# A change to a kernel

A Trainium2 kernel in raw Bass. Each change is traced through the code before it is run; then its result is given, and at the end why.

## The inputs

From the reference program:

~~~python
D_MODEL = 1024
BATCH = 1
SEQ = 256
DEPTH = 2
REL_BUCKETS = 32
REL_MAX_EXACT = 16
REL_MAX_DIST = 128
ATTN_HEADS = 8
GLA_HEADS = 4
GLA_DK = 64
GLA_DV = 128
GLA_RANK = 16
GLA_TAU = 16.0
GLA_CHUNK = 64
SWA_HEADS = ATTN_HEADS
SWA_KV_HEADS = 2
SWA_DH = 64
SWA_WINDOW = 128
MOBA_HEADS = ATTN_HEADS
MOBA_KV_HEADS = 2
MOBA_DH = 128
MOBA_BLOCK = 256
MOBA_TOPK = 3
MOBA_Q_CHUNK = 32
EPS = 1e-6
A_WIDTH = GLA_HEADS * GLA_DV
B_WIDTH = SWA_HEADS * SWA_DH
C_WIDTH = MOBA_HEADS * MOBA_DH
EVEN_WIDTH = A_WIDTH + B_WIDTH
EVEN_SPLITS = (GLA_HEADS * GLA_DK, GLA_HEADS * GLA_DK, A_WIDTH, GLA_RANK, A_WIDTH,
               B_WIDTH, SWA_KV_HEADS * SWA_DH, SWA_KV_HEADS * SWA_DH, B_WIDTH)
EVEN_COLS = 2832
ODD_SPLITS = (C_WIDTH, MOBA_KV_HEADS * MOBA_DH, MOBA_KV_HEADS * MOBA_DH, C_WIDTH)
ODD_COLS = 2560
N_EVEN = (DEPTH + 1) // 2
N_ODD = DEPTH // 2
PLE_DIM = 256
N_EVEN_2 = (DEPTH + 1) // 2
N_ODD_2 = DEPTH // 2
DA_HEADS = 4
DA_HEAD_DIM = 64
ROPE_THETA = 500000.0
def setup_inputs(seed=0):
    out = dict(first_inputs(seed))
    for name, value in second_inputs(seed + 1).items():
        if name != "x":
            out[name + "_2"] = value
    for name, value in third_inputs(seed + 2).items():
        if name != "x":
            out[name + "_3"] = value
    return out
def setup_inputs(seed=0):
    import zlib
    import numpy as np
    out = dict(_drawn_inputs(seed))
    spreads = {}
    factors = {'c_ln_b_2': 2.748,
     'attn_norm_g_3': 2.7,
     'mla_q_norm_g_3': 8.0,
     'mla_kv_norm_g_3': 8.0,
     'ffn_norm_g_3': 4.087,
     'final_norm_g_3': 2.979}
    for name, (base, spread) in spreads.items():
        noise = np.random.default_rng([zlib.crc32(name.encode()), seed]).standard_normal(out[name].shape)
        drawn = base * np.exp(spread * noise) if base else spread * noise
        out[name] = jnp.asarray(drawn.astype(out[name].dtype))
    for name, factor in factors.items():
        out[name] = (out[name] * factor).astype(out[name].dtype)
    return out
~~~

## The kernel

This version passes the check below. Parts that the changes do not touch are left out, as marked.

~~~python
import concourse.bass as bass
from concourse import mybir
F32 = mybir.dt.float32
F32R = mybir.dt.float32r
I32 = mybir.dt.int32
U32 = mybir.dt.uint32
ALU = mybir.AluOpType
ACT = mybir.ActivationFunctionType
AX_X = mybir.AxisListType.X
ENG = mybir.EngineType
ds = bass.ds
P = 128
D = 1024
KT = D // P
SEQ = 256
NT = SEQ // P
META = 16
KEYS3 = META + SEQ
CHUNK = 2048
CW = CHUNK // KT
# ... lines 21 to 23 left out
FF = 2816
FG = FF // (2 * P)
NEXP = 8
# ... lines 27 to 37 left out
SUMMED = (NEXP - 2, NEXP - 1)
MOE_PRODUCTS = 2 + 2 * (NEXP - 1) + 4
# ... lines 40 to 45 left out
    at, table = 0, {}
# ... lines 47 to 60 left out
class Prog:
    def __init__(self, e, step):
        self.e, self.own = e, step
        self.sent, self.passed = {}, {}
# ... lines 65 to 67 left out
        other.sent, other.passed = dict(self.sent), dict(self.passed)
        other.chunk, other.again = self.chunk, AHEAD + MOE_CHUNKS
        return other
    def tell(self, ins, sem):
        ins.then_inc(sem, 1)
        self.sent[sem.num] = self.sent.get(sem.num, 0) + 1
    def told(self, sem):
        return sem, self.sent[sem.num]
    def next(self, sem, by=1):
        self.passed[sem.num] = self.passed.get(sem.num, 0) + by
        return sem, self.passed[sem.num]
    def step(self, ins):
        self.tell(ins, self.own)
    def join(self):
        self.e.wait_ge(*self.told(self.own))
def last_layer(X):
    return 1 + NEXP + (NEXP if X.again else 0)
class Flow:
    def __init__(self, nc, name):
# ... lines 87 to 89 left out
        self.high_made, self.split, self.used = sem("high_made"), sem("split"), sem("used")
        self.silu, self.acted, self.act_turned = sem("silu"), sem("acted"), sem("act_turned")
        self.act_high, self.act_low = sem("act_high"), sem("act_low")
        self.chosen, self.product, self.part_high, self.part_low = (
            sem("chosen"), sem("product_made"), sem("part_high"), sem("part_low"))
# ... lines 95 to 114 left out
        self.high = buf("high", [P, RING, CHUNK], F32R)
        self.low = buf("low", [P, RING, CHUNK], F32R)
# ... lines 117 to 121 left out
        self.xT = (buf("xT_high", [P, KT, KEYS3], F32R), buf("xT_low", [P, KT, KEYS3], F32R))
# ... lines 123 to 133 left out
        self.ps = nc.alloc_psum_tensor("ps", [P, 8, 512], F32)
# ... lines 135 to 140 left out
        self.main = Flow(nc, "chunk")
# ... lines 142 to 145 left out
        at, width = CONSTS[name]
# ... lines 147 to 150 left out
        at, width = COLS[name]
        return self.cols[:, at:at + width]
    def row(self, name):
        at, width = ROWS[name]
# ... lines 155 to 172 left out
        for half in range(2):
# ... lines 174 to 190 left out
def split_high(A, k, flow, c, i=0, halves=(0, 1)):
    slot = c % RING
    for half in halves:
        cols = slice(half * HALF, (half + 1) * HALF)
        A.e.wait_ge(flow.landed[slot][half], i * 16 + (c // RING + 1) * 16)
        if half == 0 and (type(i) is not int or c >= RING):
            A.e.wait_ge(flow.used, i * RING + (c + 1 - RING))
        A.e.copy(k.high[:, slot, cols], k.ring[:, slot, cols]).then_inc(flow.high_made, 1)
def split_low(V, k, flow, c, i=0, halves=(0, 1)):
    slot = c % RING
    for half in halves:
# ... lines 202 to 205 left out
def wait_split(T, flow, c, i=0):
    T.e.wait_ge(flow.split, i * (2 * RING) + (2 * c + 2))
def weights(k, c, lo, n):
    slot = c % RING
    return k.high[:, slot, lo:lo + n], k.low[:, slot, lo:lo + n]
def times(T, out, x, w, start, stop, **more):
# ... lines 212 to 217 stand in the diff
def split_low_next(V, k, c, halves=(0, 1)):
    if c < k.n_chunks + V.again:
# ... lines 220 to 223 left out
def turn_pe(T, k, src, tiles, k_tiles, freed="parts_low", at=0):
# ... lines 225 to 229 left out
        for n, kt in enumerate(ks):
# ... lines 231 to 239 left out
        at = 8 * ("first", "third").index(gain) + kt
        return k.both_gains[:, at:at + 1]
    return 1.0 if gain is None else k.col(gain, kt)
def turn_act(A, k, tiles, k_tiles, high, gain=None, at=0, k0=0):
# ... lines 244 to 246 left out
        for n, kt in enumerate(ks):
# ... lines 248 to 251 left out
def turn_dve(V, k, tiles, k_tiles, dst, gain=None, at=0, k0=0):
    width = sum(tiles)
    high, low = dst
    for b, ks in enumerate(turn_banks(tiles, k_tiles)):
        V.e.wait_ge(*V.next(k.s["parts_high"]))
        for n, kt in enumerate(ks):
# ... lines 258 to 261 left out
def parts_made(T, k):
    T.e.wait_ge(k.s["parts_low"], T.passed[k.s["parts_low"].num])
def preload(A, k, func):
    A.e.activation(k.small[0:1, 218:219], k.small[0:1, 216:217], func)
def newton(V, k, out, var, scratch, done=None):
# ... lines 267 to 286 left out
def banks_free(T, sem):
    T.e.wait_ge(sem, T.passed[sem.num])
def turn_columns(T, k, b, t):
    for n in range(2):
        kt = 2 * b + n
        ins = T.e.transpose(k.ps[:, 4 + b, (n * NT + t) * P:(n * NT + t + 1) * P], k.h[:, t, kt * P:(kt + 1) * P],
                            k.const("ident"))
    return ins
def turn_pair(T, k, b, turned="turned"):
    turn_columns(T, k, b, 0)
    T.tell(turn_columns(T, k, b, 1), k.s[turned])
def turn_first(T, k, turned="turned"):
    turn_pair(T, k, 0, turned)
    turn_pair(T, k, 1, turned)
def turn_last(T, k, t, turned="turned"):
    for b in (2, 3):
        ins = turn_columns(T, k, b, t)
        if t == NT - 1:
            T.tell(ins, k.s[turned])
def turn_first_dve(V, k, gain):
    turn_dve(V, k, TWO, 4, k.xT, gain, at=4)
def turn_last_dve(V, k, gain):
    turn_dve(V, k, TWO, 4, tuple(part[:, 4:8, :] for part in k.xT), gain, at=6, k0=4)
def first_products(T, k, sem, bank):
# ... lines 311 to 321 stand in the diff
        turn_last(T, k, 0)
        turn_last(T, k, 1)
    else:
# ... lines 325 to 341 stand in the diff
    T.chunk += 1
def first_pairs_pe(T, k, tiles):
    c = T.chunk
# ... lines 345 to 360 stand in the diff
            x = (high[:, kt, SEQ:KEYS3], low[:, kt, SEQ:KEYS3])
            ins = times(T, k.ps[0:META, 2, 0:CW], x, weights(k, c, kt * CW, CW), kt == 0, kt == KT - 1)
    T.tell(ins, k.main.used)
# ... lines 364 to 367 left out
        ins = A.e.activation(k.work[:, SCR + t * 512:SCR + (t + 1) * 512], k.h[:, t, cols], ACT.Square,
                             accum_out=squares_of(k, 0)[:, 2 * half + t:2 * half + t + 1])
# ... lines 370 to 382 left out
def deferred_act(A, k, gain, sem, first, last, twice=False, start=False):
    turn_act(A, k, TWO, 4, k.xT[0], gain, at=4)
    if start:
        split_high(A, k, k.main, A.chunk)
    A.e.wait_ge(sem, A.passed.get(sem.num, 0) + first)
# ... lines 388 to 414 left out
def scale_twice_dve(V, k, ahead=None):
# ... lines 416 to 418 left out
        ins = V.e.tensor_tensor(gained[:, t, :], k.h[:, t, :], k.wide[:, 0, :], ALU.mult)
# ... lines 420 to 434 left out
    V.e.wait_ge(*V.told(k.s["gained"]))
# ... lines 436 to 438 left out
    at = WIDE_ROWS.index(name)
# ... lines 440 to 461 left out
    for kt in range(KT):
        ins = T.e.transpose(k.ps[:, 7, kt * META:(kt + 1) * META], meta_of(k)[:, kt * P:(kt + 1) * P],
                            k.const("ident", META)[:, 0:META])
    T.tell(ins, k.s["meta_turned"])
def meta_parts_dve(V, k):
    scaled_rows = k.work[:, 6144 + D:6144 + D + KT * META].rearrange("p (k m) -> p k m", k=KT)
    high, low = (part[:, :, SEQ:KEYS3] for part in k.xT)
# ... lines 469 to 478 left out
    def __init__(self, k, c0, u0, n, i=0):
        par = n % 2
        self.n, self.i, self.e, self.first, self.last = n, i, n // FG, n % FG == 0, n % FG == FG - 1
        self.up = (c0 + 3 * n - 1 if n else c0, c0 + 3 * n if n else c0 + 1)
# ... lines 483 to 485 left out
        self.bank, self.turned = k.ps[:, 4 + par, :], k.ps[:, 6 + par, 0:2 * P]
        self.act = k.area(SWI, 2, 2 * P)[:, par, :]
        self.silu = k.area(SWI + 512, 2, 2 * P)[:, par, :]
        self.parts = tuple(part[:, 2 * P * par:2 * P * (par + 1)] for part in k.smallT)
# ... lines 490 to 504 left out
def dense_pe(T, k, u):
    high, low = k.xT
    flow, c0 = k.main, T.chunk
    acts = hidden_of(k)[2]
    sem, parts = k.s["added"], k.s["parts_low"]
    def products(f, c, m, kts):
        for kt in kts:
            ins = times(T, k.ps[:, 4 + f, m * SEQ:(m + 1) * SEQ], weights(k, c, kt * CW + m * P, P),
# ... lines 513 to 532 stand in the diff
        for m in range(2):
            ins = products(f, c, m, range(KT))
        ins.then_inc(flow.used, 1)
    def sums(f, t, half, c, start=False, stop=False):
        return times(T, k.ps[:, 2 * t + half, :], tuple(part[:, f, t * P:(t + 1) * P] for part in acts),
# ... lines 538 to 544 left out
    def turn_round(i, start=False):
# ... lines 546 to 549 left out
        down(1, c0 + 3, i, start).then_inc(flow.used, 1)
# ... lines 551 to 557 left out
        ins = T.e.matmul(k.ps[:, 6, t * P:(t + 1) * P], k.const("tril")[:, P - 1:P].to_broadcast([P, P]),
                         scale_rows(k)[1][:, t, :], start=True, stop=True)
    T.tell(ins, k.s["scale_spread"])
    products(1, c0 + 1, 1, range(KT)).then_inc(flow.used, 1)
# ... lines 562 to 571 left out
    down(1, c - 1, i, False).then_inc(flow.used, 1)
# ... lines 573 to 578 left out
        T.tell(sums(1, t, 0, c, stop=True), k.s["ffn_made"])
    sums(0, 0, 1, c)
    T.tell(sums(1, 0, 1, c, stop=True), k.s["ffn_made"])
# ... lines 582 to 586 left out
    sums(1, 1, 1, c, stop=True).then_inc(flow.used, 1)
    T.chunk += FFN_CHUNKS
    T.next(k.s["ffn_added"], 2)
def skip_split(A, k, flow, c, i=0):
    if type(i) is not int or c < k.n_chunks + A.again:
        split_high(A, k, flow, c, i)
def skip_split_low(V, k, flow, c, i=0):
    if type(i) is not int or c < k.n_chunks + V.again:
        split_low(V, k, flow, c, i)
def dense_act(A, k, u):
    flow, c0 = k.main, A.chunk
    places, sums, (high, low) = hidden_of(k)
# ... lines 599 to 601 left out
    def parts(f, i, last=False):
# ... lines 603 to 605 left out
        else:
            A.e.wait_ge(flow.used, i * RING + (c0 + 1 + last))
        A.e.copy(high[:, f, :], places[:, f, :]).then_inc(flow.act_high, 1)
# ... lines 609 to 625 left out
def dense_dve(V, k, u):
    flow, c0 = k.main, V.chunk
    places, sums, (high, low) = hidden_of(k)
    spread, diagonal = scale_rows(k)
    def scale(f, i, c):
        V.e.wait_ge(flow.used, i * RING + c + 1)
# ... lines 632 to 635 left out
    def parts(f, i):
        V.e.wait_ge(flow.act_high, i * 2 + (units_signalled(u) + f + 1))
        V.e.tensor_tensor(low[:, f, :], places[:, f, :], high[:, f, :].bitcast(F32), ALU.subtract).then_inc(
            flow.act_low, 1)
    V.e.wait_ge(*V.told(k.s["scaled"]))
    for t in range(NT):
        ins = V.e.tensor_scalar(diagonal[:, t, :], k.const("ident"), scale_of(k)[:, t:t + 1], None, ALU.mult)
# ... lines 643 to 666 left out
def dense_out_dve(V, k, t, half):
    if t and half:
        V.e.wait_ge(k.main.used, V.chunk)
# ... lines 670 to 674 left out
def heads_made(T, k):
    for name in ("heads_v", "heads_a"):
        if T.passed.get(k.s[name].num):
            T.e.wait_ge(k.s[name], T.passed[k.s[name].num])
# ... lines 679 to 686 left out
def attended(T, k):
    T.e.wait_ge(k.s["outed"], T.passed[k.s["outed"].num])
def wait_product(X, k, n, n_all, made):
    if n < n_all - 1:
        X.e.wait_ge(*X.next(made))
    else:
        X.e.wait_ge(k.main.used, X.chunk + 1)
# ... lines 694 to 734 left out
class Steps:
# ... lines 736 to 741 left out
        self.at, self.all = (0, keys[0]), sum(keys)
# ... lines 743 to 762 left out
    def got(self, k, h):
        bank, at = self.outs[h % 2]
        return k.ps[:, bank, at:at + NT * self.dv]
def step_pe(T, k, a, s):
# ... lines 767 to 794 left out
    if 0 <= h < a.heads:
        bank, at = a.prob[h % 2]
# ... lines 797 to 818 left out
        ins = A.e.activation(L, L, ACT.Exp, bias=nmax[:, s, t:t + 1], accum_out=total[:, s, t:t + 1])
    A.tell(ins, k.s["soft"])
def spread_act(A, k, a, s):
# ... lines 822 to 824 left out
    bank, at = a.prob[h % 2]
# ... lines 826 to 828 left out
    ins = A.e.copy(k.probT[:, h % 2, 0:3, :].rearrange("p b w -> p (b w)"), k.ps[:, bank, at:at + 3 * P])
    if a.meta:
        ins = A.e.copy(k.probM[0:META, h % 2, :, :].rearrange("p b w -> p (b w)"), a.meta_rows(k))
# ... lines 832 to 834 left out
def mask_dve(V, k, a, s):
# ... lines 836 to 843 left out
    V.e.wait_ge(*V.told(k.s["masked_l"]))
# ... lines 845 to 847 left out
        ins = V.e.tensor_reduce(nmax[:, s, t:t + 1], a.row_of(k, s, t), AX_X, ALU.max, negate=True)
# ... lines 849 to 862 left out
        ins = V.e.tensor_tensor(a.out(h), got, total[:, h, :].unsqueeze(2).to_broadcast([P, NT, a.dv]), ALU.mult)
# ... lines 864 to 876 left out
def set_up_sync(k):
# ... lines 878 to 887 left out
        for half in range(2):
# ... lines 889 to 891 left out
    sp.dma_start(e.up, a["gla_up"]).then_inc(s["params"], 16)
# ... lines 893 to 919 left out
        ins = T.e.matmul(k.ps[0:8, 6 + kind, 0:BIAS], k.small[0:33, 192:200], bucket[:, kind, 0:BIAS],
                         start=True, stop=True)
# ... lines 922 to 942 left out
def chunk_pe(T, k, m, tiles, after=None, within=None, bank=None):
    c = T.chunk
    high, low = k.xT
# ... lines 946 to 950 left out
    for t, rows in enumerate(tiles):
        out = k.ps[0:rows, m % 2 if bank is None else bank, t * CW:(t + 1) * CW] if t < NT else k.ps[0:rows, 2, 0:CW]
        if t == NT and m:
            T.e.wait_ge(k.s["evac"], T.passed[k.s["evac"].num] + 1)
        for kt in range(KT):
# ... lines 956 to 964 left out
def evac_act(A, k, dst, m, func=None, at=None, r=None, bank=None):
    A.e.wait_ge(k.main.used, A.chunk + 1)
    got = k.ps[:, m % 2 if bank is None else bank, :].rearrange("p (t w) -> p t w", t=NT)
    at = m * CW if at is None else at
    if r is None:
        ins = A.e.activation(dst[:, :, at:at + CW], got, func or ACT.Copy)
    else:
        for t in range(NT):
# ... lines 973 to 989 stand in the diff
            T.chunk += 1
    if n == 7 and part == 1:
        T.next(k.s["added"], 3)
def half_dve(V, k, n):
# ... lines 994 to 996 left out
    else:
# ... lines 998 to 1008 stand in the diff
    else:
        turn_first(T, k)
        T.next(k.s["parts_low"], 2)
    for part in range(2):
        half_pe(T, k, 7, part)
# ... lines 1014 to 1051 left out
        self.up, self.downT = k.work[0:16, 4608:4864], k.work[0:16, 4864:5120]
# ... lines 1053 to 1087 left out
    for kt in range(KT):
        w = tuple(part[:, kt, :] for part in g.down_parts)
        ins = times(T, k.ps[0:16, 2, 0:SEQ], w, (k.xT[0][:, kt, 0:SEQ], k.xT[1][:, kt, 0:SEQ]), kt == 0, kt == KT - 1)
# ... lines 1091 to 1094 left out
        ins = T.e.matmul(k.ps[:, 3, t * 256:(t + 1) * 256], g.downT[:, t * P:(t + 1) * P], g.up, start=True, stop=True)
# ... lines 1096 to 1101 left out
        for pair in range(2):
# ... lines 1103 to 1135 left out
def even_pe(T, k):
# ... lines 1137 to 1169 left out
    def after10(t):
        if t == 0:
            T.e.wait_ge(*T.next(k.s["copied"]))
            T.e.wait_ge(k.s["evac"], T.passed[k.s["evac"].num] + 1)
# ... lines 1174 to 1180 left out
    jobs.pe(T, k, range(2, 3))
    T.e.wait_ge(*T.next(k.s["gla_done"]))
# ... lines 1183 to 1191 stand in the diff
    half_pe(T, k, 3, 0)
# ... lines 1193 to 1199 stand in the diff
    a, r = g.swa(k), scale_of(k)
    split_high_next(A, k, 2)
    scaled(A, k)
    evac_act(A, k, g.pr, 0, r=r)
# ... lines 1204 to 1210 left out
    A.step(A.e.activation(g.t1, g.t1, ACT.Exp, scale=-1.0))
    A.join()
    A.tell(A.e.activation(g.t1, g.t1, ACT.Ln, bias=1.0), s["logged"])
    evac_act(A, k, g.pr, 1, r=r)
# ... lines 1215 to 1217 left out
    evac_act(A, k, g.pr, 2, r=r)
# ... lines 1219 to 1221 left out
    A.e.activation(g.t2, g.b, ACT.Exp, scale=-1.0)
# ... lines 1223 to 1226 left out
    evac_act(A, k, g.pr, 3, r=r)
# ... lines 1228 to 1230 left out
    evac_act(A, k, g.pr, 4, ACT.Silu, r=r)
    split_high_next(A, k, 7)
    evac_act(A, k, g.pr, 5, ACT.Silu, r=r)
    split_high_next(A, k, 8)
    evac_act(A, k, g.pr, 6, ACT.Silu, r=r)
    A.e.wait_ge(*A.next(s["gla_made"]))
    for b in range(2):
        ins = A.e.copy(k.mix[:, :, 0:512].rearrange("p t (h u e) -> p t h u e", h=2, u=2)[:, :, :, b, :],
                       k.ps[:, 4 + b, :].rearrange("p (h t e) -> p t h e", h=2, t=NT))
    A.tell(ins, s["copied"])
    split_high_next(A, k, 9)
    evac_act(A, k, g.pr, 7, ACT.Silu, r=r)
# ... lines 1243 to 1245 left out
    evac_act(A, k, g.pr, 8, r=r)
    split_high_next(A, k, 11)
    evac_act(A, k, g.pr, 9, r=r)
    jobs_act(A, k, g.swa_jobs, SWA_BANKS, range(2))
    split_high_next(A, k, 12)
    evac_act(A, k, g.pr, 10, r=r)
    jobs_act(A, k, g.swa_jobs, SWA_BANKS, range(2, 3))
    turn_act(A, k, TWO, 4, k.xT[0], at=1)
# ... lines 1254 to 1266 left out
def even_dve(V, k):
    g, ps, s = Even(k), k.ps, k.s
# ... lines 1269 to 1274 left out
        ins = V.e.scalar_tensor_tensor(g.t2[:, t, :], g.z[:, t, :], scale_of(k)[:, t:t + 1], g.b_up, ALU.mult, ALU.add)
# ... lines 1276 to 1296 left out
    V.e.wait_ge(*V.told(s["cleared"]))
    mask = k.const("tri").bitcast(U32).unsqueeze(1).to_broadcast([P, NT, P])
    for h in range(4):
        ins = V.e.copy_predicated(g.attT[:, h], mask, g.out(k, h).rearrange("p (t c) -> p t c", t=NT))
# ... lines 1301 to 1305 left out
        for pair in range(2):
# ... lines 1307 to 1359 left out
def odd_pe(T, k):
# ... lines 1361 to 1387 left out
    T.e.wait_ge(k.s["outed"], T.passed[k.s["outed"].num] + 1)
# ... lines 1389 to 1398 left out
    half_pe(T, k, 2, 0)
    half_pe(T, k, 2, 1)
    step_pe(T, k, a, 9)
    half_pe(T, k, 3, 0)
# ... lines 1403 to 1409 stand in the diff
    a = o.steps(k)
# ... lines 1411 to 1618 left out
def mixer_pe(T, k):
# ... lines 1620 to 1635 left out
    T.e.wait_ge(k.s["evac"], T.passed[k.s["evac"].num] + 1)
# ... lines 1637 to 1643 left out
    chunk_pe(T, k, 11, TWO)
    T.e.wait_ge(*T.next(k.s["mixed"]))
# ... lines 1646 to 1657 stand in the diff
    zT, bT, cT = conv_of(k)
    c0, r = A.chunk, scale_of(k)
# ... lines 1660 to 1690 left out
def mixer_dve(V, k):
# ... lines 1692 to 1718 left out
    V.e.wait_ge(*V.told(k.s["outed"]))
# ... lines 1720 to 1763 left out
def ple_gate_pe(T, k, m):
    c = T.chunk
    high, low = k.xT
# ... lines 1767 to 1773 left out
def ple_last_gate_pe(T, k):
    c = T.chunk
    high, low = k.xT
# ... lines 1777 to 1799 left out
def ple_pe(T, k, sem):
    p_tm, pT, gate, tmp = ple_of(k)
    T.tell(first_products(T, k, sem, 0), k.main.used)
# ... lines 1803 to 1813 left out
def ple_act(A, k, gain, twice=False):
    p_tm, pT, gate, tmp = ple_of(k)
    c0 = A.chunk
    def sigmoid(m):
        A.e.wait_ge(k.main.used, A.chunk + 1)
# ... lines 1819 to 1823 left out
    def pair(b):
# ... lines 1825 to 1840 left out
    added = A.passed.get(k.s["prod_out"].num, 0)
    A.e.wait_ge(k.s["prod_out"], added + 2)
# ... lines 1843 to 1854 left out
def ple_dve(V, k, gain):
# ... lines 1856 to 1858 left out
    def out(n):
# ... lines 1860 to 1863 left out
        else:
            V.e.wait_ge(k.main.used, c0 + 3)
# ... lines 1866 to 1869 left out
    def pair(b):
        V.e.wait_ge(*V.next(k.s["parts_high"]))
# ... lines 1872 to 1896 left out
def spatial_pe(T, k):
# ... lines 1898 to 1913 left out
            meta_pe(T, k)
# ... lines 1915 to 1928 stand in the diff
    mu, var, r = k.small[:, 0:2], k.small[:, 4:6], k.small[:, 8:10]
    c0 = A.chunk
    def evac(n):
        evac_act(A, k, z, n, ACT.Gelu, (n + 4) % 8 * CW, scale_of(k))
# ... lines 1933 to 1946 left out
    A.e.wait_ge(*A.told(k.s["evac"]))
# ... lines 1948 to 1966 left out
def spatial_dve(V, k):
# ... lines 1968 to 1980 left out
    V.e.wait_ge(*V.told(k.s["centred"]))
# ... lines 1982 to 1997 left out
    def groups(pair):
        V.e.wait_ge(*V.next(k.s["gated_mm"]))
        V.e.wait_ge(k.s["evac"], evac + 5 + pair)
# ... lines 2001 to 2044 left out
def router_operand_act(A, k, half):
    xs = Route(k).xs
    A.e.wait_ge(k.s["heads_turned"], A.next(k.s["heads_turned"], 2)[1] - 1)
# ... lines 2048 to 2052 left out
def router_operand_dve(V, k, half):
    xs = Route(k).xs
    V.e.wait_ge(*V.next(k.s["heads_turned"], 2))
# ... lines 2056 to 2060 left out
def route_pe(T, k):
    r, ps, s = Route(k), k.ps, k.s
    def scores(kts):
        for t in range(NT):
            for kt in kts:
                ins = T.e.matmul(ps[:, 3, t * 8:(t + 1) * 8], r.xs[:, kt, t * P:(t + 1) * P], r.rw[:, kt, :],
                                 start=(t == 0 and kt == 0), stop=(kt == KT - 1), skip_group_check=True)
# ... lines 2068 to 2079 stand in the diff
    T.e.wait_ge(*T.next(s["chosen_made"]))
    T.e.matmul(ps[:, 0, 0:16], k.const("upto"), r.chosen.rearrange("p t e -> p (t e)"), start=True, stop=True)
    T.tell(T.e.matmul(ps[:, 0, 8:16], r.ones, r.chosen[:, 0, :], start=False, stop=True, skip_group_check=True),
           s["counted"])
    T.e.matmul(ps[:, 1, 0:8], r.ones, r.chosen[:, 0, :], start=True, stop=False)
    T.tell(T.e.matmul(ps[:, 1, 0:8], r.ones, r.chosen[:, 1, :], start=False, stop=True), s["counted"])
    T.e.wait_ge(*T.next(s["normed"]))
def route_act(A, k):
# ... lines 2088 to 2090 left out
    A.e.wait_ge(s["added"], A.passed[s["added"].num] + 6)
    A.step(square_act(A, k, 0))
    preload(A, k, ACT.Sqrt)
    router_operand_act(A, k, 1)
    A.e.wait_ge(*A.next(s["added"], 8))
# ... lines 2096 to 2106 stand in the diff
    r, ps, s, sm = Route(k), k.ps, k.s, k.small
    experts = k.const("experts")
    V.e.memset(r.ones, 1.0)
    V.step(V.e.memset(r.place, 0.0))
# ... lines 2111 to 2132 left out
    V.tell(V.e.tensor_tensor(d, d, scale_of(k), ALU.mult), s["diff"])
    V.e.wait_ge(*V.next(s["counted"]))
# ... lines 2135 to 2143 stand in the diff
                                            r.place[:, t, 0:NEXP], ALU.is_equal, ALU.mult))
    V.join()
# ... lines 2146 to 2166 left out
    for t in range(NT):
        V.step(V.e.tensor_scalar(r.gates[:, t, :], experts, r.idf[:, t, 0:1], rr[:, t:t + 1], ALU.is_equal, ALU.mult))
        V.step(V.e.tensor_scalar(r.pick[:, t, :], experts, r.idf[:, t, 1:2], e1[:, t:t + 1], ALU.is_equal, ALU.mult))
        V.join()
        V.step(V.e.tensor_tensor(r.gates[:, t, :], r.gates[:, t, :], r.pick[:, t, :], ALU.add))
# ... lines 2172 to 2178 stand in the diff
        self.sel, self.spread = k.area(1024, NT, P), k.spread
        self.weighted = k.area(4096, NEXP * NT, P)
        self.chosen = self.weighted
# ... lines 2182 to 2191 left out
def slot_tokens(k, u):
    return tuple(part[:, :, u * SLOTS:(u + 1) * SLOTS] for part in k.xT)
def by_half(rows, half):
    return rows[:, 4 * half:4 * half + 4, :]
def out_parts(k, e, half):
    return tuple(by_half(part, half) for part in slot_tokens(k, e % 2))
# ... lines 2198 to 2203 left out
def moe_pe(T, k, flow, c0, u0, read=None):
# ... lines 2205 to 2225 left out
    def up(g, j, turned=None):
        c = g.up[j]
        wait_split(T, flow, c, g.i)
        x = slot_tokens(k, g.e % 2)
        for n in range(KT // 2):
            if n == 2 and turned is not None:
                turn(turned)
# ... lines 2233 to 2238 stand in the diff
            ins = T.e.transpose(g.turned[:, f * P:(f + 1) * P], g.act[:, f * P:(f + 1) * P], ident)
        ins.then_inc(flow.act_turned, 1)
    def down(g, c, i, last=False):
# ... lines 2242 to 2246 left out
        for f, half in order:
            ins = times(T, ps[:, 2 * (g.e % 2) + half, :], tuple(part[:, f * P:(f + 1) * P] for part in g.parts),
                        weights(k, c, f * D + half * 512, 512), g.first and f == 0, g.last and f == 1,
                        skip_group_check=True)
            if last and (f, half) == (1, 0):
                T.tell(ins, flow.half_down)
        ins.then_inc(flow.used, 1)
# ... lines 2254 to 2266 left out
    def one(g):
        before = Round(k, c0, u0, g.n - 1, g.i)
        if g.first:
            T.e.wait_ge(*T.next(flow.part_low, 2))
# ... lines 2271 to 2280 left out
    else:
        T.e.wait_ge(*T.next(flow.chosen))
        gather(2, 0)
        gather(3, 1)
    more = None
    if read is not None:
        T.e.wait_ge(*T.next(k.s["routed"]))
# ... lines 2288 to 2307 stand in the diff
def moe_act(A, k, flow, c0, u0, read=None):
    m, ps, more = Moe(k), k.ps, None
    def high(u, bank, n):
        A.e.wait_ge(*A.next(flow.product))
# ... lines 2312 to 2315 left out
    def gates(n):
        A.e.wait_ge(*A.next(flow.w_turned))
        if n > SUMMED[0]:
            A.e.wait_ge(*A.told(flow.gates_made))
# ... lines 2320 to 2324 left out
    def silu(g):
        A.e.wait_ge(flow.used, g.i * RING + (g.up[1] + 1))
        A.e.activation(g.silu, g.hidden[:, 0, :], ACT.Silu).then_inc(flow.silu, 1)
    def parts(g):
        A.e.wait_ge(flow.act_turned, g.count())
        A.e.copy(g.parts[0], g.turned).then_inc(flow.act_high, 1)
    def keep(e, n):
        A.e.wait_ge(flow.used, c0 + 3 * n + 2)
        A.tell(A.e.copy(m.out(e), ps[:, 2 * (e % 2):2 * (e % 2) + 2, :].rearrange("p b w -> p (b w)")), flow.kept)
    def beside(e, r):
# ... lines 2335 to 2339 left out
        if e == NEXP - 1 and r == NEXP + 2:
            A.e.wait_ge(*A.told(flow.gates_made))
# ... lines 2342 to 2360 left out
    if read is not None:
        A.e.wait_ge(*A.next(k.s["routed"]))
        more = read()
# ... lines 2364 to 2371 left out
    A.e.wait_ge(flow.used, c0 + MOE_CHUNKS)
    rows(SUMMED[1], out_sums(k, SUMMED[1]), 1)
    return more
def moe_dve(V, k, flow, c0, u0, gates, place, read=None):
    m, ps, more = Moe(k), k.ps, None
# ... lines 2377 to 2384 left out
    def low(u, bank, n):
        V.e.wait_ge(*V.next(flow.part_high))
# ... lines 2387 to 2391 left out
    def rows(e, src):
        for half in range(2):
            high, low_part = out_parts(k, e, half)
            V.e.wait_ge(*V.next(flow.part_high))
# ... lines 2396 to 2425 left out
    def parts(g):
        V.e.wait_ge(flow.act_high, g.count())
        V.e.tensor_tensor(g.parts[1], g.turned, g.parts[0].bitcast(F32), ALU.subtract).then_inc(flow.act_low, 1)
# ... lines 2429 to 2459 left out
    if read is not None:
        V.e.wait_ge(*V.told(k.s["routed"]))
        more = read()
# ... lines 2463 to 2470 left out
def moe_add_dve(V, k, turn):
    for half in range(2):
        cols = slice(half * 512, (half + 1) * 512)
        for t in range(NT):
            V.e.wait_ge(k.main.product, turn * MOE_PRODUCTS + MOE_PRODUCTS - 4 + 2 * half + t + 1)
# ... lines 2476 to 2479 left out
def moe_again_pe(T, k):
    T.e.wait_ge(*T.next(k.main.moe_added, 4))
    ident = k.const("ident")
    T.e.transpose(k.ps[:, 4, 0:P], ident, ident).then_inc(k.main.used, AHEAD)
# ... lines 2484 to 2520 left out
def block2_pe(T, k):
# ... lines 2522 to 2526 left out
    more = moe_pe(T, k, k.main, T.chunk, 1, lambda: overflow(k, ENG.PE))
    T.chunk += MOE_CHUNKS
    return more
def block2_act(A, k):
# ... lines 2531 to 2539 left out
    more = moe_act(A, k, k.main, A.chunk, 1, lambda: overflow(k, ENG.Activation))
    A.chunk += MOE_CHUNKS
    return more
def block2_dve(V, k):
# ... lines 2544 to 2558 left out
    more = moe_dve(V, k, k.main, V.chunk, 1, r.gates, r.place, lambda: overflow(k, ENG.DVE))
# ... lines 2560 to 2617 left out
def evac3_act(A, k, b3, m, mat=None, width=CW):
    A.e.wait_ge(k.main.used, A.chunk + 1)
# ... lines 2620 to 2644 left out
def index_dve(V, k, b3, heads):
    for h in heads:
        V.e.wait_ge(*V.next(k.s["relu_made"]))
        if h:
            V.e.wait_ge(*V.told(k.s["idx_added"]))
# ... lines 2650 to 2659 left out
def choose_dve(V, k, b3, s):
    at = (0, b3.keys[0])
    if s == 0:
        V.join()
        V.e.wait_ge(*V.told(k.s["idx_added"]))
# ... lines 2665 to 2685 left out
def small_norm_act(A, k, b3):
    ss, r = k.small[:, 12:17], k.small[:, 20:25]
    preload(A, k, ACT.Sqrt)
    A.e.wait_ge(*A.told(k.s["evac"]))
# ... lines 2690 to 2710 left out
def ukv_pe(T, k, b3):
# ... lines 2712 to 2718 left out
    T.e.wait_ge(k.s["evac"], T.passed[k.s["evac"].num] + 2)
    for n in range(2):
        x = tuple(part[:, 0, 2 * P:KEYS3] for part in b3.ckvT)
        ins = times(T, meta_kv(k, n), x, weights(k, c, n * 512, 512), True, True)
    T.tell(ins, k.main.used)
    T.chunk += 1
def meta_kv(k, n):
    return k.ps[0:META, (7, 2)[n], :]
# ... lines 2727 to 2738 stand in the diff
        T.next(k.s["small_out"], 3)
def between_pe(T, k, b3, mla, dsa):
    c, evac = T.chunk, k.s["evac"]
    high, low = k.xT
    def products(t, rows, kts):
        out = k.ps[0:rows, 1, t * CW:(t + 1) * CW] if t < NT else k.ps[0:rows, 2, 0:CW]
        for kt in kts:
            x = (high[:, kt, t * P:t * P + rows], low[:, kt, t * P:t * P + rows])
            ins = times(T, out, x, weights(k, c, kt * CW, CW), kt == 0, kt == KT - 1)
        return ins
# ... lines 2749 to 2754 left out
    T.e.wait_ge(k.s["masked_l"], T.passed[k.s["masked_l"].num] + len(mla.score))
# ... lines 2756 to 2770 left out
def block3_pe(T, k):
# ... lines 2772 to 2783 left out
    T.e.wait_ge(*T.next(k.s["small_out"], 4))
    T.e.wait_ge(*T.next(k.s["index_roped"]))
# ... lines 2786 to 2792 stand in the diff
    for rows, src in ((META, b3.meta_rows[:, 160:224]), (P, b3.pr[:, 0, 160:224]), (P, b3.pr[:, 1, 160:224])):
        ins = T.e.transpose(k.ps[0:64, INDEX_JOB_BANKS[0], at:at + P], src, k.const("ident"))
# ... lines 2795 to 2801 left out
    def after5(t):
# ... lines 2803 to 2805 left out
        if t == 1:
            T.e.wait_ge(*T.next(k.s["mla_roped"]))
            T.e.wait_ge(k.s["small_out"], T.passed[k.s["small_out"].num])
            mla_jobs.pe(T, k, range(6))
        if t == 2:
            mla_jobs.pe(T, k, range(6, 12))
            T.e.wait_ge(k.s["relu_made"], T.passed[k.s["relu_made"].num])
# ... lines 2813 to 2829 left out
    for n in range(4):
        for part in range(2):
            if (n, part) == (2, 0):
                banks_free(T, k.s["evac"])
            if (n, part) != (3, 1):
                half_pe(T, k, n, part)
            step_pe(T, k, dsa, 2 + 2 * n + part)
# ... lines 2837 to 2843 stand in the diff
    b3 = Third(k)
# ... lines 2845 to 2866 left out
    A.e.wait_ge(k.main.used, A.chunk + 1)
# ... lines 2868 to 2921 left out
    A.e.wait_ge(k.main.used, A.chunk + 1)
# ... lines 2923 to 3026 left out
def gathers_pool(G, k, turn):
    m, flow, r, first = Moe(k), k.main, Route(k), 1 - turn
    product = turn * MOE_PRODUCTS
# ... lines 3030 to 3070 left out
def experts_pool(G, k):
    scatter_pool(G, k)
    G.e.wait_ge(*G.next(k.s["routed"]))
    more = overflow(k, ENG.Pool)
# ... lines 3075 to 3108 left out
def tensor_program(k):
    T = Prog(k.nc.tensor, None)
    block1_pe(T, k)
    more = block2_pe(T, k)
# ... lines 3113 to 3120 left out
def scalar_program(k):
# ... lines 3122 to 3124 left out
    more = block2_act(A, k)
# ... lines 3126 to 3133 left out
def vector_program(k):
# ... lines 3135 to 3137 left out
    more = block2_dve(V, k)
# ... lines 3139 to 3154 left out
def sync_program(k):
# ... lines 3156 to 3159 left out
    more = overflow(k, ENG.SP)
# ... lines 3161 to 3217 left out
def weight_stream(w):
# ... lines 3219 to 3229 left out
    def swiglu(w1, w3, w2):
        e = w1.shape[0]
        up = np.empty((e, FF // P, P, KT, 2, P), w1.dtype)
        up[:, :, :, :, 0] = w1.reshape(e, KT, P, FF // P, P).transpose(0, 3, 2, 1, 4)
        up[:, :, :, :, 1] = w3.reshape(e, KT, P, FF // P, P).transpose(0, 3, 2, 1, 4)
        up = up.reshape(e * FG, 2, P, CHUNK)
        down = w2.reshape(e * FG, 2, P, D).transpose(0, 2, 1, 3).reshape(e * FG, P, CHUNK)
        up, down = up.reshape(e, FG, 2, P, CHUNK), down.reshape(e, FG, P, CHUNK)
# ... lines 3238 to 3244 left out
    def experts(w1, w3, w2):
        n = NEXP * FG
        up = np.empty((NEXP, FG, 2, P, KT // 2, 2, 2 * P), w1.dtype)
        for m, a in enumerate((w1, w3)):
            up[..., m, :] = a.reshape(NEXP, 2, KT // 2, P, FG, 2 * P).transpose(0, 4, 1, 3, 2, 5)
        up = up.reshape(n, 2, P, CHUNK)
# ... lines 3251 to 3272 left out
    parts = [
# ... lines 3274 to 3283 left out
def small_arrays(w):
# ... lines 3285 to 3302 left out
    up, b_up = w["gla_w_up"][0], w["gla_b_up"][0][None]
# ... lines 3304 to 3313 left out
def host_arrays(inputs):
    import numpy as np
    w = {name: np.asarray(a) for name, a in inputs.items()}
    parts = weight_stream(w)
# ... lines 3318 to 3332 left out
~~~

## The check

Each version is built for the chip and then run in the instruction-level simulator with its race detector on. The run must end, and the outputs must be finite and agree with the reference within bounds. A version can fail by a data race, a semaphore race, a deadlock, NaN or inf, wrong values, a read of memory that it has not written, or a refusal by the build. The simulator fills memory that was never written with NaN and refuses most reads of bytes that still belong to an earlier tile. The race detector takes semaphore waits and drains, with what follows from them, as order. Queue order serves between TensorE's matmuls and transposes, except in the row-tile case below; on another engine it does not order a compute instruction's write after an earlier compute instruction's read, whatever the distance. It also counts as data races, when nothing orders them, two engines on one PSUM bank and 32-partition quadrant, reads included; two matmuls from different row tiles of one tiling mode into one bank and quadrant; and two Pool instructions in which different Q7 cores both read or both write the same 16 partitions, the cores being counted from each operand's start partition. A wait on an engine's compute instruction covers its earlier compute instructions. Most reads of SBUF or PSUM bytes last written under another tensor's name are refused, padding included.

## Change 1, to the kernel above

~~~diff
--- before.py
+++ after.py
@@ -212,6 +212,15 @@
     T.e.matmul(out, x[0], w[0], start=start, stop=False, **more)
     T.e.matmul(out, x[0], w[1], start=False, stop=False, **more)
     return T.e.matmul(out, x[1], w[0], start=False, stop=stop, **more)
+def high_times(T, out, x, w, start, **more):
+    T.e.matmul(out, x[0], w[0], start=start, stop=False, **more)
+    T.e.matmul(out, x[0], w[1], start=False, stop=False, **more)
+def low_times(T, out, x, w, stop, **more):
+    return T.e.matmul(out, x[1], w[0], start=False, stop=stop, **more)
+def wait_high(T, k, short=0):
+    T.e.wait_ge(k.s["parts_high"], T.passed[k.s["parts_low"].num] - short)
+def wait_low(T, k, short=0):
+    T.e.wait_ge(k.s["parts_low"], T.passed[k.s["parts_low"].num] - short)
 def split_high_next(A, k, c, halves=(0, 1)):
     if c < k.n_chunks + A.again:
         split_high(A, k, k.main, c, 0, halves)
@@ -311,11 +320,15 @@
     c = T.chunk
     high, low = k.xT
     parts = k.s["parts_low"]
-    def products(t, kts):
+    def terms(t, kt):
+        x = (high[:, kt, t * P:(t + 1) * P], low[:, kt, t * P:(t + 1) * P])
+        return T, k.ps[:, bank, t * CW:(t + 1) * CW], x, weights(k, c, kt * CW, CW)
+    def high_products(t, kts):
         for kt in kts:
-            x = (high[:, kt, t * P:(t + 1) * P], low[:, kt, t * P:(t + 1) * P])
-            ins = times(T, k.ps[:, bank, t * CW:(t + 1) * CW], x, weights(k, c, kt * CW, CW), t == 0 and kt == 0,
-                        kt == KT - 1, skip_group_check=True)
+            high_times(*terms(t, kt), t == 0 and kt == 0, skip_group_check=True)
+    def low_products(t, kts):
+        for kt in kts:
+            ins = low_times(*terms(t, kt), kt == KT - 1, skip_group_check=True)
         return ins
     if sem is None:
         T.e.wait_ge(k.s["x_last"], 16)
@@ -325,17 +338,26 @@
         T.e.wait_ge(sem, T.passed[sem.num] - 1)
         turn_last(T, k, 0)
     T.e.wait_ge(k.main.split, 2 * c + 1)
-    T.e.wait_ge(parts, T.passed[parts.num])
-    products(0, range(4))
+    wait_high(T, k, 1)
+    high_products(0, range(2))
+    wait_high(T, k)
+    high_products(0, range(2, 4))
+    wait_low(T, k)
+    low_products(0, range(4))
     if sem is not None:
         T.e.wait_ge(sem, T.passed[sem.num])
         turn_last(T, k, 1)
-    products(1, range(4))
+    high_products(1, range(4))
+    low_products(1, range(4))
     wait_split(T, k.main, c)
     for b in range(2):
-        T.e.wait_ge(*T.next(parts))
+        T.next(parts)
+        wait_high(T, k)
         for t in range(NT):
-            ins = products(t, range(4 + 2 * b, 6 + 2 * b))
+            high_products(t, range(4 + 2 * b, 6 + 2 * b))
+        wait_low(T, k)
+        for t in range(NT):
+            ins = low_products(t, range(4 + 2 * b, 6 + 2 * b))
     return ins
 def first_chunk_pe(T, k):
     T.tell(first_products(T, k, k.s["added"], 0), k.main.used)
@@ -345,16 +367,22 @@
     high, low = k.xT
     wait_split(T, k.main, c)
     T.e.wait_ge(k.s["evac"], T.next(k.s["evac"], N_OUT)[1] - 1)
+    def terms(t, kt):
+        x = (high[:, kt, t * P:(t + 1) * P], low[:, kt, t * P:(t + 1) * P])
+        return T, k.ps[:, 0, t * CW:(t + 1) * CW], x, weights(k, c, kt * CW, CW)
     for b in range(4):
-        T.e.wait_ge(*T.next(k.s["parts_low"]))
+        T.next(k.s["parts_low"])
+        wait_high(T, k)
         for t in range(NT):
             if (b, t) == (1, 1):
                 T.e.wait_ge(*T.next(k.s["prod_out"]))
                 turn_pair(T, k, 3)
             for kt in (2 * b, 2 * b + 1):
-                x = (high[:, kt, t * P:(t + 1) * P], low[:, kt, t * P:(t + 1) * P])
-                ins = times(T, k.ps[:, 0, t * CW:(t + 1) * CW], x, weights(k, c, kt * CW, CW), t == 0 and kt == 0,
-                            kt == KT - 1, skip_group_check=True)
+                high_times(*terms(t, kt), t == 0 and kt == 0, skip_group_check=True)
+        wait_low(T, k)
+        for t in range(NT):
+            for kt in (2 * b, 2 * b + 1):
+                ins = low_times(*terms(t, kt), kt == KT - 1, skip_group_check=True)
     if len(tiles) > NT:
         T.e.wait_ge(*T.next(k.s["meta_parts"]))
         for kt in range(KT):
@@ -513,20 +541,38 @@
                         (high[:, kt, 0:SEQ], low[:, kt, 0:SEQ]), m == 0 and kt == 0, kt == KT - 1,
                         skip_group_check=True)
         return ins
+    def high_products(m, kts):
+        for kt in kts:
+            out, w = k.ps[:, 4, m * SEQ:(m + 1) * SEQ], weights(k, c0, kt * CW + m * P, P)
+            T.e.matmul(out, w[0], high[:, kt, 0:SEQ], start=(m == 0 and kt == 0), stop=False, skip_group_check=True)
+            T.e.matmul(out, w[1], high[:, kt, 0:SEQ], start=False, stop=False, skip_group_check=True)
+    def low_products(m, kts):
+        for kt in kts:
+            out, w = k.ps[:, 4, m * SEQ:(m + 1) * SEQ], weights(k, c0, kt * CW + m * P, P)
+            ins = T.e.matmul(out, w[0], low[:, kt, 0:SEQ], start=False, stop=(kt == KT - 1), skip_group_check=True)
+        return ins
     def first():
         T.e.wait_ge(flow.split, 2 * c0 + 1)
         T.e.wait_ge(sem, T.passed[sem.num] - 1)
         turn_last(T, k, 0)
-        T.e.wait_ge(parts, T.passed[parts.num])
-        products(0, c0, 0, range(4))
+        wait_low(T, k, 1)
+        products(0, c0, 0, range(2))
+        wait_high(T, k)
+        high_products(0, range(2, 4))
+        wait_low(T, k)
+        low_products(0, range(2, 4))
         T.e.wait_ge(sem, T.passed[sem.num])
         turn_last(T, k, 1)
         products(0, c0, 1, range(4))
         wait_split(T, flow, c0)
         for b in range(2):
-            T.e.wait_ge(*T.next(parts))
+            T.next(parts)
+            wait_high(T, k)
             for m in range(2):
-                ins = products(0, c0, m, range(4 + 2 * b, 6 + 2 * b))
+                high_products(m, range(4 + 2 * b, 6 + 2 * b))
+            wait_low(T, k)
+            for m in range(2):
+                ins = low_products(m, range(4 + 2 * b, 6 + 2 * b))
         ins.then_inc(flow.used, 1)
     def up(f, c, i=0):
         wait_split(T, flow, c, i)
@@ -973,17 +1019,27 @@
             ins = A.e.activation(dst[:, t, at:at + CW], got[:, t, :], func or ACT.Copy, scale=r[:, t:t + 1])
     A.tell(ins, k.s["evac"])
     A.chunk += 1
-def half_pe(T, k, n, part):
+def half_pe(T, k, n, part, fresh=False):
     c, t, bank = T.chunk, n % NT, n % 3
     high, low = k.xT
     if part == 0:
         wait_split(T, k.main, c)
         if n >= 3:
             T.e.wait_ge(*T.next(k.s["added"]))
-    for kt in range(2 * part, 2 * part + 2):
+    def terms(kt):
         at = 4 * (n // 4) + kt
-        x = tuple(half[:, at, t * P:(t + 1) * P] for half in k.xT)
-        ins = times(T, k.ps[:, bank, :], x, weights(k, c, kt * 512, 512), kt == 0, kt == 3)
+        return T, k.ps[:, bank, :], tuple(half[:, at, t * P:(t + 1) * P] for half in k.xT), weights(k, c, kt * 512, 512)
+    pair = range(2 * part, 2 * part + 2)
+    if fresh:
+        wait_high(T, k, 1 - part)
+        for kt in pair:
+            high_times(*terms(kt), kt == 0)
+        wait_low(T, k, 1 - part)
+        for kt in pair:
+            ins = low_times(*terms(kt), kt == 3)
+    else:
+        for kt in pair:
+            ins = times(*terms(kt), kt == 0, kt == 3)
     if part == 1:
         T.tell(ins, k.s["half_made"] if t == 0 else k.main.used)
         if t == NT - 1:
@@ -998,11 +1054,11 @@
         V.e.wait_ge(k.main.used, V.chunk + 1)
         V.chunk += 1
     V.tell(V.e.tensor_tensor(k.h[:, t, cols], k.h[:, t, cols], k.ps[:, n % 3, :], ALU.add), k.s["added"])
-def last_halves_pe(T, k, router=False):
+def last_halves_pe(T, k, router=False, fresh=True):
     added = k.s["added"]
     for n in (4, 5, 6):
         for part in range(2):
-            half_pe(T, k, n, part)
+            half_pe(T, k, n, part, fresh and n == 4)
     T.e.wait_ge(added, T.passed[added.num] + 2)
     if router:
         turn_first(T, k, "heads_turned")
@@ -1183,9 +1239,8 @@
     turn_pe(T, k, k.mix_tile, TWO, 4, at=1)
     step_pe(T, k, a, 1)
     heads_made(T, k)
-    parts_made(T, k)
     for n in range(6):
-        half_pe(T, k, n // 2, n % 2)
+        half_pe(T, k, n // 2, n % 2, n < 2)
         step_pe(T, k, a, 2 + n)
     step_pe(T, k, a, 8)
     step_pe(T, k, a, 9)
@@ -1193,7 +1248,6 @@
     attended(T, k)
     turn_pe(T, k, lambda t, rows: k.mix[:, t, 512:1024], TWO, 4, at=5)
     half_pe(T, k, 3, 1)
-    parts_made(T, k)
     last_halves_pe(T, k)
 def even_act(A, k):
     g, s = Even(k), k.s
@@ -1403,7 +1457,6 @@
     attended(T, k)
     turn_pe(T, k, lambda t, rows: k.mix[:, t, 512:1024], TWO, 4, at=3)
     half_pe(T, k, 3, 1)
-    parts_made(T, k)
     last_halves_pe(T, k)
 def odd_act(A, k):
     o = Odd(k)
@@ -1646,12 +1699,11 @@
     turn_pe(T, k, k.mix_tile, TWO, 4, at=5)
     T.e.wait_ge(*T.next(k.s["evac"], 2))
     plain_pe(T, k, m.gate, 3)
-    parts_made(T, k)
     for n in range(4):
         for part in range(2):
-            half_pe(T, k, n, part)
+            half_pe(T, k, n, part, n == 0)
     T.e.wait_ge(*T.next(k.s["conv_low"]))
-    last_halves_pe(T, k)
+    last_halves_pe(T, k, fresh=False)
 def mixer_act(A, k):
     m = Mixer(k)
     a = m.steps(k)
@@ -1915,14 +1967,12 @@
     chunk_pe(T, k, 7, TWO, after7)
     groups(range(4, 8))
     T.e.wait_ge(*T.next(k.s["evac"], 2))
-    parts_made(T, k)
     for n in range(4):
         for part in range(2):
-            half_pe(T, k, n, part)
+            half_pe(T, k, n, part, n == 0)
         if n == 1:
             T.e.wait_ge(*T.next(k.s["spatial_done"], 2))
             turn_pe(T, k, lambda t, rows: k.mix[:, t, 512:1024], TWO, 4, at=4)
-    parts_made(T, k)
     last_halves_pe(T, k, router=True)
 def spatial_act(A, k):
     z, wsT, scr, normed_v = spatial_of(k)
@@ -2068,12 +2118,12 @@
         return ins
     T.e.wait_ge(s["added"], T.passed[s["added"].num] - 1)
     turn_last(T, k, 0, "heads_turned")
+    T.e.wait_ge(s["added"], T.passed[s["added"].num])
+    turn_last(T, k, 1, "heads_turned")
     T.e.wait_ge(*T.next(s["router_loaded"], 16))
     T.e.wait_ge(*T.next(s["xs_act"]))
     T.e.wait_ge(*T.next(s["xs_dve"]))
     scores(range(4))
-    T.e.wait_ge(s["added"], T.passed[s["added"].num])
-    turn_last(T, k, 1, "heads_turned")
     T.e.wait_ge(*T.next(s["xs_act"]))
     T.e.wait_ge(*T.next(s["xs_dve"]))
     T.tell(scores(range(4, 8)), s["route_made"])
@@ -2096,11 +2146,11 @@
     A.join()
     A.tell(square_act(A, k, 1), s["squared"])
     root_act(A, k, scale_of(k))
-    preload(A, k, ACT.Exp)
     scaled(A, k)
     for t in range(NT):
         ins = A.e.activation(k.mix[:, t, :], k.h[:, t, :], ACT.Copy, scale=scale_of(k)[:, t:t + 1])
     A.tell(ins, s["normed"])
+    preload(A, k, ACT.Exp)
     A.e.wait_ge(*A.next(s["diff"]))
     A.tell(A.e.activation(k.small[:, 212:214], k.small[:, 210:212], ACT.Exp), s["expd"])
 def route_dve(V, k):
@@ -2135,9 +2185,10 @@
     V.step(V.e.tensor_tensor(r.place[:, :, 0:8], ps[:, 0, 0:16].rearrange("p (t e) -> p t e", t=NT), r.chosen,
                              ALU.mult))
     V.join()
+    choose_first(V, k, r.place)
+    V.e.wait_ge(*V.told(k.main.chosen))
     V.step(V.e.tensor_scalar(r.place, r.place, 1.0, None, ALU.subtract))
     V.join()
-    choose_first(V, k, r.place)
     for rank in range(2):
         for t in range(NT):
             V.step(V.e.scalar_tensor_tensor(r.hot[:, NT * rank + t, :], experts, r.idf[:, t, rank:rank + 1],
@@ -2172,7 +2223,7 @@
 def choose_first(V, k, place):
     m = Moe(k)
     for t in range(NT):
-        ins = V.e.tensor_scalar(m.sel[:, t, :], m.slots, place[:, t, 0:1], None, ALU.is_equal)
+        ins = V.e.tensor_scalar(m.sel[:, t, :], m.slots, 1.0, place[:, t, 0:1], ALU.add, ALU.is_equal)
     V.tell(ins, k.main.chosen)
 class Moe:
     def __init__(self, k):
@@ -2233,6 +2284,19 @@
             kt = j * (KT // 2) + n
             ins = times(T, g.bank, (x[0][:, kt, :], x[1][:, kt, :]), weights(k, c, n * 512, 512), kt == 0, kt == KT - 1)
         ins.then_inc(flow.used, 1)
+    def first_up(g, j, made):
+        c = g.up[j]
+        x = slot_tokens(k, g.e % 2)
+        def terms(n):
+            kt = j * (KT // 2) + n
+            return T, g.bank, (x[0][:, kt, :], x[1][:, kt, :]), weights(k, c, n * 512, 512)
+        wait_split(T, flow, c, g.i)
+        for n in range(KT // 2):
+            high_times(*terms(n), j == 0 and n == 0)
+        T.e.wait_ge(flow.part_low, made)
+        for n in range(KT // 2):
+            ins = low_times(*terms(n), j == 1 and n == KT // 2 - 1)
+        ins.then_inc(flow.used, 1)
     def turn(g):
         T.e.wait_ge(flow.acted, g.count())
         for f in range(2):
@@ -2288,20 +2352,23 @@
         more = read()
     start = Round(k, c0, u0, 0)
     for j in range(2):
-        T.e.wait_ge(*T.next(flow.part_low))
-        up(start, j)
+        made = T.next(flow.part_low)[1]
+        T.e.wait_ge(flow.part_high, made)
+        first_up(start, j, made)
     expert_rounds(k, c0, u0, ENG.PE, one, lambda e: (e == 0 and not T.again) or e == NEXP - 1)
     T.e.wait_ge(*T.next(flow.spread_made, 2))
     turn(Round(k, c0, u0, NEXP * FG - 1))
     for e in SUMMED:
         for half in range(2):
-            T.e.wait_ge(*T.next(flow.part_low))
-            for t in range(NT):
-                for n, part in enumerate(out_parts(k, e, half)):
+            made = T.next(flow.part_low)[1]
+            for n, part in enumerate(out_parts(k, e, half)):
+                T.e.wait_ge((flow.part_high, flow.part_low)[n], made)
+                for t in range(NT):
                     ins = T.e.matmul(token_sums(k, half, t), m.spread[:, e, t * P:(t + 1) * P], part,
-                                     start=(e == SUMMED[0] and n == 0), stop=(e == SUMMED[1] and n == 1))
-                if e == SUMMED[1]:
-                    T.tell(ins, flow.product)
+                                     start=(e == SUMMED[0] and n == 0), stop=(e == SUMMED[1] and n == 1),
+                                     skip_group_check=True)
+                    if e == SUMMED[1] and n == 1:
+                        T.tell(ins, flow.product)
         if e == SUMMED[0]:
             down(Round(k, c0, u0, NEXP * FG - 1), c0 + MOE_CHUNKS - 1, 0, last=True)
     return more
@@ -2727,12 +2794,22 @@
 def uq_pe(T, k, b3, part):
     c = T.chunk
     wait_split(T, k.main, c)
+    def terms(n, t, kt):
+        x = tuple(part[:, kt, t * P:(t + 1) * P] for part in b3.cqT)
+        return T, k.ps[:, 3 + n, t * CW:(t + 1) * CW], x, weights(k, c, kt * 768 + n * CW, CW)
     for n in part:
+        if n == 0:
+            wait_high(T, k)
+            for t in range(NT):
+                for kt in range(2):
+                    high_times(*terms(n, t, kt), t == 0 and kt == 0, skip_group_check=True)
+            wait_low(T, k)
         for t in range(NT):
             for kt in range(2):
-                x = tuple(part[:, kt, t * P:(t + 1) * P] for part in b3.cqT)
-                ins = times(T, k.ps[:, 3 + n, t * CW:(t + 1) * CW], x, weights(k, c, kt * 768 + n * CW, CW), kt == 0,
-                            kt == 1)
+                if n == 0:
+                    ins = low_times(*terms(n, t, kt), kt == 1, skip_group_check=True)
+                else:
+                    ins = times(*terms(n, t, kt), kt == 0, kt == 1)
         T.tell(ins, k.main.used if n == 2 else k.s["small_made"])
     if 2 in part:
         T.chunk += 1
@@ -2786,7 +2863,6 @@
     T.e.wait_ge(*T.next(k.s["pool_roped"]))
     index = Jobs(T, k, b3.index_jobs, INDEX_JOB_BANKS)
     index.pe(T, k, range(2))
-    parts_made(T, k)
     uq_pe(T, k, b3, range(1))
     heads_made(T, k)
     at = 0
@@ -2837,7 +2913,6 @@
     attended(T, k)
     turn_pe(T, k, lambda t, rows: k.mix[:, t, 512:1024], TWO, 4, at=3)
     half_pe(T, k, 3, 1)
-    parts_made(T, k)
     last_halves_pe(T, k)
     dense_pe(T, k, last_layer(T))
 def block3_act(A, k):
~~~

### Trace

1. Hunks in order.
- Helpers: `times` is divided into `high_times` (x high by w high and w low) and `low_times` (x low by w high). `wait_high` and `wait_low` wait on `parts_high` and `parts_low`, both at a value from `T.passed[parts_low]`.
- `first_products`, `first_pairs_pe`: high terms after `parts_high`, low terms after `parts_low`. Banks `bank` and 0.
- `dense_pe.first`: the same in bank 4.
- `half_pe(fresh)`, `last_halves_pe(fresh)`: banks n % 3. Several `parts_made` are removed (even, odd, mixer, spatial, block 3).
- `route_pe`: `turn_last(T, k, 1)` comes before the first scores. `route_act`: the Exp preload comes later.
- `route_dve` and `choose_first`: selection before the subtraction, against slots + 1.
- `moe_pe`: `first_up`, and the SUMMED loop ordered by part.
- `uq_pe`: bank 3 is divided for n = 0.

2. Does a count taken from `parts_low` fit `parts_high`? `turn_dve` does `V.e.wait_ge(*V.next(k.s["parts_high"]))` once per bank, and `ple_dve` once per pair. The PE's old code counts one `parts_low` per bank or pair as well: `T.next(k.s["parts_low"], 2)` after a two-bank `turn_first`. With base B and passed B+2, `wait_high(T, k, 1)` asks for B+1 (kt 0, 1) and `wait_high(T, k)` for B+2 (kt 2, 3). The ACT signalling lines are left out; the printed V waits show equal counts.

3. `first_products` flags. t=0: high kt 0 starts, high 1, 2, 3 add, low 0..3 add. t=1 never starts. The Trainium skill's PSUM page says the first matmul clears the bits of the whole bank and a later one without the flag overwrites where the bit is clear, so t=1, kt=0, high by w high overwrites columns 256..511 and the rest accumulates. In the loop, b=0 covers kt 4, 5 and b=1 covers kt 6, 7, with stop at low kt 7. All 3 × 8 terms per t are present once.

4. Can bank 0 still be read by DVE when only the high part is awaited? The last halves n = 4, 5, 6, 7 use banks 1, 2, 0, 1. Before the first product, `T.e.wait_ge(sem, T.passed[sem.num] - 1)` requires the add of n=6, the reader of bank 0. After dense, the output bank is `2 * t + half`; the add of bank 0 is not the last one, so the same wait covers it. After MoE it means three of four adds. Closed.

5. `first_pairs_pe`: b=0 waits B+1 high, does four kt/t pairs high, waits B+1 low. At (1, 1) the PE waits `prod_out` and turns pair 3 into bank 7, now after high count 2 rather than low count 2. The h columns come under `prod_out`, and the transpose does not touch bank 0. Bank 0 itself has the explicit `evac` wait ahead of it, kept. No wait ahead of that turn depends on pair 3, and the b=1 low part comes from a pair already turned. No cycle.

6. `dense_pe.first` writes bank 4, and `turn_columns` uses `4 + b`, so bank 4 held kt 0, 1. Does DVE still read it? The first product follows `wait_low(T, k, 1)`, the low part of exactly that bank, which itself followed the high copy. Bank 5 may still be read during products on bank 4, which is a different bank. `high_products(0, range(2, 4))` needs count 2 high, `low_products` count 2 low, and only then does m=1 use kt 0..3. The flags match `m == 0 and kt == 0`. The careful case holds.

7. `half_pe(fresh)`. Even: n=0, part 0 waits short=1 on high then low; part 1 waits for everything. The turn was `at=1`, banks 1 and 2. Half 0 writes bank 0, and half 1 writes bank 1 only after the full low wait. `step_pe(a, 2)` now runs before the second pair is done; its bank constants are left out, but `step_pe(a, 1)` already ran ahead of the old `parts_made` and all steps coexist with halves in banks 0..2. Was bank 0 free of chunk 10? `evac_act(..., 10)` precedes `turn_act(..., at=1)` on ACT, so a high wait covers it.

8. `last_halves_pe`: n=4 reads xT tiles 4, 5 (part 0) and 6, 7 (part 1), matching short 1 and 0. The full low wait in part 1 precedes n=5, 6 and `turn_first` into banks 4, 5, so the turned banks 5, 6 (even), 3, 4 (odd, block 3) and 4, 5 (spatial) are free by then. The mixer passes `fresh=False`, because its second half is awaited with `conv_low`; its first half is awaited at n == 0. Spatial calls its second turn after n == 1, past the first fresh waits.

9. Router: does the earlier `added` wait close a cycle? The last add needs half 7, issued before `route_pe`, not the scores. `turn_last` writes banks 6, 7, scores bank 3. `heads_turned` is raised sooner, which no printed wait forbids. The preload writes only `small[0:1, 218:219]`, which the normed copies do not touch; Exp is still preloaded before the Exp activation.

10. `choose_first`: place holds count × chosen. Old: slot == place − 1; new: slot + 1 == place. For count 3 both pick slot 2; unchosen 0 matches no slot from 0 on. An immediate 1.0 and a `[P, 1]` pointer are both allowed as scalars. The in-place subtraction afterwards overwrites bytes that sel reads; `V.e.wait_ge(*V.told(k.main.chosen))` closes that. Another caller for the overflow turn, if there is one, is left out and cannot be judged.

11. `first_up`: j=0 starts at n=0, j=1 stops at n=3 and adds to the same bank 4. The awaited value `made` is base+1 then base+2 on both semaphores; V takes one `part_high` per low part. Could bank 4 be a gather bank whose low read is still pending? The calls `gather(2, 0)` and `gather(3, 1)` suggest banks 2, 3, with the body left out. The router's reads of banks 4..7 are behind `xs_act` and `xs_dve`.

12. SUMMED: per half, high into both t, then low into both t. Each output is a 512-column bank, so interleaving t does not mix accumulation bits. The product is told four times, for e=7, n=1, in the order half, t, as `moe_add_dve` counts. Bank 7 holds the turned last round, read by DVE. `V.rows` handles both halves in one call, so the half-0 low wait covers earlier DVE work before half 1 is written. The half-0 banks depend on `token_sums`, left out.

13. `uq_pe`: t=0, kt=0 starts, t=1 overwrites on cleared bits, low adds after `wait_low`. The removed `parts_made` is replaced inside n == 0. Whether bank 3 was a turn bank for cq lies in left-out lines.

14. Weighing: no printed line shows a missing order, a lost term or a wrong count. The riskiest new access is the early write of bank 4 in `dense_pe.first`, closed by `wait_low(T, k, 1)`. What remains are the unseen bank choices behind `uq_pe` and `token_sums`. The forecast is that the version passes.

Verdict before the run: it passes the check (chance of passing: 75 in 100).

### Result

The version passed the check. It also gave the right result on a Trainium2 chip.

## Why change 1 passed

A near version failed with a data race:

~~~text
PsumBankConflict: PSUM bank conflict (core 0): PE WRITE(ps) and the earlier DVE READ(ps) both use PSUM bank 4, partitions 0-31, and nothing orders them: the earlier instruction is DVE instruction #418 and engine PE is only synchronized with DVE instructions through #416.
[cut]
~~~

From that version to this one:

~~~diff
--- before.py
+++ after.py
@@ -556,10 +556,10 @@
         T.e.wait_ge(sem, T.passed[sem.num] - 1)
         turn_last(T, k, 0)
-        wait_high(T, k, 1)
-        high_products(0, range(2))
+        wait_low(T, k, 1)
+        products(0, c0, 0, range(2))
         wait_high(T, k)
         high_products(0, range(2, 4))
         wait_low(T, k)
-        low_products(0, range(4))
+        low_products(0, range(2, 4))
         T.e.wait_ge(sem, T.passed[sem.num])
         turn_last(T, k, 1)
~~~

The riskiest place is `dense_pe.first`. `turn_columns` writes the turned columns of pair 0 into `k.ps[:, 4 + b, ...]` with b = 0, which is bank 4. The first up product also goes to `k.ps[:, 4, ...]`. ScalarE makes the high part from that bank, and VectorE then reads it to make the low part. `parts_high` at count B+1 shows only that the high part exists; VectorE's own read follows it.

The near version began bank 4 after `wait_high(T, k, 1)`. Its message names a PE write and a DVE read of bank 4, with DVE instruction #418 unordered and PE synchronized only through #416. The read is likely the low-part subtraction of pair 0, whose lines are left out.

Here `wait_low(T, k, 1)` precedes `products(0, c0, 0, range(2))`, so VectorE has finished with bank 4. Pair 1 lies in bank 5, so its high products may start on `wait_high(T, k)`. `low_products(0, range(2, 4))` supplies the remaining low terms, and each term occurs once.

The rule is in the message and the check. The Trainium skill's PSUM page says the same of the chip: two engines on one bank and quadrant at once collide. Two other early starts differ: `first_products` writes `bank`, which is 0 at its printed calls, and `first_pairs_pe` writes bank 0, while their turned pairs lie in banks 4 to 7. For `first_up`, the SUMMED loop and `uq_pe` the banks cannot be compared from the printed lines.

The trace in hindsight. Step 6 decided it: it saw bank 4 as both turned pair and product output, and closed it with `wait_low(T, k, 1)`. The near version's message confirms that risk. Steps 2, 7, 11, 12 and 13 rested partly on left-out lines: the ACT increments of `parts_high`, the bank constants of `step_pe`, the gather banks, `token_sums`, and the bank of the turned cq. Step 10 left open another caller of `choose_first`. The pass shows that none of these fails the check; it does not show the missing lines. The separate chip run gave the right result.

To carry over. When a matmul is moved ahead of the low-part wait, compare its output bank with the bank holding the transposes: if they are the same, the high-part semaphore is not enough, and the wait must cover VectorE's low-part read.
